# A change to a kernel

A Trainium2 kernel in Tile. Each change is traced through the code before it is run; then its result is given, and at the end why.

## The inputs

From the reference program:

~~~python
D_MODEL = 1024
BATCH = 1
SEQ = 1024
DEPTH = 1
N_MEM = 256
A_HEADS = 4
A_HEAD_DIM = 64
A_V_DIM = 2 * A_HEAD_DIM
B_GROUPS = ((128, 1), (512, 4), (2048, 16))
B_HEADS_PER_GROUP = 4
B_HEAD_DIM = 128
C_HEADS = 4
C_HEAD_DIM = 128
N_BRANCHES = 3
BRANCH_WIDTH = 512
D_FF = -(-8 * D_MODEL // (3 * 256)) * 256
Q_BLOCK = 128
EPS = 1e-6
ALIBI_MAX_BIAS = 8.0
A_QK_COLS = A_HEADS * 2 * A_HEAD_DIM
A_V_COLS = A_HEADS * A_V_DIM
B_COLS = len(B_GROUPS) * B_HEADS_PER_GROUP * B_HEAD_DIM
C_Q_COLS = C_HEADS * C_HEAD_DIM
IN_SIZES = (A_QK_COLS, A_QK_COLS, A_V_COLS, B_COLS, B_COLS, B_COLS, C_Q_COLS)
D_IN = sum(IN_SIZES)
DEPTH_2 = 2
MEM_LEN = 256
HEAD_DIM = 64
N_MIX_HEADS = D_MODEL // HEAD_DIM
N_MEM_HEADS = 4
N_TOK_HEADS = N_MIX_HEADS - N_MEM_HEADS
TOK_WIDTH = N_TOK_HEADS * HEAD_DIM
MEM_WIDTH = N_MEM_HEADS * HEAD_DIM
MIX_WIDTH = TOK_WIDTH + MEM_WIDTH
Q_LORA = 384
KV_LORA = 256
QK_NOPE = 64
QK_ROPE = 32
V_DIM = HEAD_DIM
QK_DIM = QK_NOPE + QK_ROPE
CONV_W = 4
def setup_inputs(seed=0):
    out = dict(first_inputs(seed))
    for name, value in second_inputs(seed + 1).items():
        if name != "x":
            out[name + "_2"] = value
    return out
def setup_inputs(seed=0):
    import zlib
    import numpy as np
    out = dict(_drawn_inputs(seed))
    spreads = {}
    factors = {'norm_mix': 3.367,
     'b_gate': 8.0,
     'a_q_norm': 5.952,
     'a_k_norm': 6.366,
     'a_lambda_k1': 8.0,
     'a_lambda_q2': 8.0,
     'a_subln': 6.578,
     'b_q_norm': 8.0,
     'b_k_norm': 8.0,
     'mem_norm': 8.0,
     'c_q_norm': 8.0,
     'c_k_norm': 8.0,
     'norm_ffn': 3.95,
     'mem_2': 3.108,
     'mla_q_norm_2': 8.0,
     'mla_w_uq_2': 2.713,
     'mla_kv_norm_2': 8.0,
     'lru_conv_b_2': 6.271,
     'lru_b_rgate_2': 64.0,
     'lru_b_igate_2': 64.0,
     'w_mem_kv_2': 2.995,
     'ln_g_2': 3.972,
     'ln_b_2': 3.506}
    for name, (base, spread) in spreads.items():
        noise = np.random.default_rng([zlib.crc32(name.encode()), seed]).standard_normal(out[name].shape)
        drawn = base * np.exp(spread * noise) if base else spread * noise
        out[name] = __import__('jax').numpy.asarray(drawn.astype(out[name].dtype))
    for name, factor in factors.items():
        out[name] = (out[name] * factor).astype(out[name].dtype)
    return out
~~~

## The kernel

This version passes the check below. Parts that the changes do not touch are left out, as marked.

~~~python
import math
from contextlib import contextmanager
from itertools import chain, islice
import concourse.bass as bass
import concourse.tile as tile
from concourse import mybir
from concourse.masks import make_identity
F32 = mybir.dt.float32
F32R = mybir.dt.float32r
F16 = mybir.dt.float16
I32 = mybir.dt.int32
AF = mybir.ActivationFunctionType
ALU = mybir.AluOpType
AX = mybir.AxisListType
PSUM = bass.MemoryType.PSUM
DRAM = bass.MemoryType.DRAM
P = 128
T = 1024
D = 1024
NTB = T // P
DFF = 2816
EPS = 1e-6
ALPHA = 4.0 ** 0.25
LAMBDA_INIT = 0.8 - 0.6 * math.exp(-0.3 * 0)
SLOPES_A = [2.0 ** (-8.0 * i / 4) for i in range(1, 5)]
SLOPES_B = [2.0 ** (-8.0 * i / 12) for i in range(1, 13)]
DILATION = [1, 4, 16]
MASKED = -(2.0 ** 100)
INV_FREQ = [
    float.fromhex(s)
    for s in (
        "0x1.0000000000000p+0", "0x1.1feb340000000p-1", "0x1.43d1360000000p-2", "0x1.6c310e0000000p-3",
        "0x1.99999a0000000p-4", "0x1.ccab860000000p-5", "0x1.030dc40000000p-5", "0x1.235a720000000p-6",
        "0x1.47ae140000000p-7", "0x1.7089380000000p-8", "0x1.9e7c6e0000000p-9", "0x1.d22a500000000p-10",
        "0x1.0624de0000000p-10", "0x1.26d42c0000000p-11", "0x1.4b96be0000000p-12", "0x1.74eea60000000p-13",
    )
]
def two_pi_parts(n, bits):
    from fractions import Fraction
    two_pi = Fraction(6283185307179586476925286766559005768394, 10 ** 39)
    parts = []
    for i in range(n):
        e = math.floor(math.log2(float(two_pi)))
        q = Fraction(2) ** (e - bits + 1)
        v = (two_pi // q) * q if i < n - 1 else Fraction(float(two_pi))
        parts.append(float(v))
        two_pi -= v
    return parts
class Kernel:
    def __init__(self, tc, ins, out):
        self.tc, self.nc, self.I, self.out = tc, tc.nc, ins, out
        self.n = 0
    BASE = {"wr": 2, "wh": 4, "wl": 4, "st1": 10, "st2": 8, "st4": 8, "st8": 4, "st8i": 1, "st12": 2, "lw": 1}
    PHASES = [
        {"pa": 9, "pe": 6, "px": 2, "hl": 2, "nm": 2, "sq": 2, "oa": 1, "bb": 1, "bst": 3, "bcs": 2, "gt": 2, "ev": 3},
        {"pa": 9, "pe": 8, "px": 4, "nm": 2, "sq": 1, "ev": 4},
        {"ct": 10, "u": 4, "hl": 8, "nm": 2, "ev": 2, "rp": 1, "kr": 2},
        {"pb": 8, "e": 2, "u": 4, "hl": 3, "nm": 2, "ev": 2, "av": 1},
        {"pb": 7, "u": 8, "gb": 2, "hl": 2, "nm": 4, "ev": 3, "bns": 2, "av": 1},
    ]
    BANKS = [
        {"mm": 3, "sc": 2, "tr": 2, "pv": 1},
        {"mm": 6, "tr": 2},
        {"mm": 5, "tr": 2, "pv": 1},
        {"mm": 1, "sc": 2, "tr": 2, "pv": 1},
        {"mm": 3, "sc": 1, "tr": 2, "pv": 1},
    ]
    @contextmanager
    def phase(self, i):
        with self.tc.tile_pool(name=f"p{i}", bufs=1) as self.work, self.tc.tile_pool(
            name=f"ps{i}", bufs=1, space=PSUM
        ) as self.psp:
            self.bufs, self.banks = self.PHASES[i], self.BANKS[i]
            yield
    def name(self, s):
        self.n += 1
        return f"{s}{self.n}"
    def sb(self, tag, shape, dtype=F32):
        pool, bufs = (self.base, self.BASE) if tag in self.BASE else (self.work, self.bufs)
        return pool.tile(list(shape), dtype, name=self.name(tag), tag=tag, bufs=bufs[tag])
    def pa(self, shape=(P, 1024), dtype=F32):
        return self.sb("pa", shape, dtype)
    def pb(self, shape=(P, 1024), dtype=F32):
        return self.sb("pb", shape, dtype)
    def pe(self, shape=(P, 1024), dtype=F32):
        return self.sb("pe", shape, dtype)
    def px(self, shape=(P, 1024), dtype=F32):
        return self.sb("px", shape, dtype)
    def hl(self):
        t = self.sb("hl", (P, 2, 512), F32R)
        return t, t[:, 0, :], t[:, 1, :]
    def ev(self, shape=(P, 512), dtype=F32):
        return self.sb("ev", shape, dtype)
    def t2(self, name):
        return self.tp.tile([P, 4, 512], F32R, name=self.name(name), tag="t2", bufs=8)
    def st(self, n):
        return self.sb(f"st{n}", (P, n))
    def ps(self, tag):
        return self.psp.tile([P, 512], F32, name=self.name(tag), tag=tag, bufs=self.banks[tag])
    def ps2(self, tag):
        return self.psp.tile([P, 1024], F32, name=self.name(tag), tag=tag, bufs=self.banks[tag])
    def scratch(self, shape, s="scr"):
        nm = self.name(s)
        return self.dram.tile(list(shape), F32, name=nm, tag=nm)
    def dma(self, out, in_):
        self.nc.sync.dma_start(out=out, in_=in_)
    def split(self, h, l, src, scale=None):
        nc = self.nc
        if scale is None:
            nc.scalar.copy(h, src)
            nc.vector.tensor_sub(l, src, h.bitcast(F32))
        else:
            nc.scalar.activation(out=h, in_=src, func=AF.Copy, scale=scale)
            nc.vector.scalar_tensor_tensor(
                out=l, in0=src, scalar=scale, in1=h.bitcast(F32), op0=ALU.mult, op1=ALU.subtract
            )
    def weights(self, parts, a, b, eng=None):
        n = a * b
        ts = [self.sb(tag, (P, 1024), dt) for tag, dt in (("wr", F32), ("wh", F32R), ("wl", F32R))]
        raw, hi, lo = [t[:, :n].rearrange("p (a b) -> p a b", a=a) for t in ts]
        for dst, src in parts:
            self.dma(dst(raw), src)
        self.nc.scalar.copy(ts[1][:, :n], ts[0][:, :n])
        (eng or self.weight_lo).tensor_tensor(
            out=ts[2][:, :n], in0=ts[0][:, :n], in1=ts[1][:, :n].bitcast(F32), op=ALU.subtract
        )
        return hi, lo
    def slab(self, w, c0, n=128):
        k = w.shape[0] // P
        h, l = self.weights([(lambda t: t, w.rearrange("(k p) m -> p k m", p=P)[:, :, c0:c0 + n])], k, n)
        return [(h[:, i, :], l[:, i, :]) for i in range(k)]
    def pieces(self, w, c0, n, eng=None):
        k = w.shape[0] // P
        out = []
        for i in range(0, k, 2):
            m = min(2, k - i)
            src = w[i * P:(i + m) * P, c0:c0 + n].rearrange("(k p) m -> p k m", p=P)
            h, l = self.weights([(lambda t: t, src)], m, n, eng)
            out += [(h[:, j, :], l[:, j, :]) for j in range(m)]
        return out
    def mm3(self, out, pairs):
        terms = [t for (ah, al), (bh, bl) in pairs for t in ((ah, bh), (ah, bl), (al, bh))]
        self.mmf(out, terms)
    def mmw(self, out, pairs, side, first):
        if not first:
            return self.mm3(out, pairs)
        head, tail = [], []
        for (ah, al), (bh, bl) in pairs:
            head += [(ah, bh), (al, bh) if side else (ah, bl)]
            tail.append((ah, bl) if side else (al, bh))
        self.mmf(out, head + tail)
    def mmf(self, out, pairs, stop=True):
        n = len(pairs)
        for i, (a, b) in enumerate(pairs):
            self.nc.tensor.matmul(out, lhsT=a, rhs=b, start=(i == 0), stop=(stop and i == n - 1))
    def rstd(self, ss, n, d):
        nc = self.nc
        r = self.st(n)
        nc.gpsimd.tensor_scalar(r, ss, 1.0 / d, EPS, op0=ALU.mult, op1=ALU.add)
        nc.gpsimd.tensor_tensor(out=r, in0=r, in1=self.neghalf.to_broadcast([P, n]), op=ALU.pow)
        return r
    def row_rstd(self, x, d):
        ss = self.st(2)
        for i in range(2):
            junk = self.sb("sq", (P, 512))
            self.nc.scalar.activation(
                out=junk[:, :d // 2], in_=x[:, i * d // 2:(i + 1) * d // 2], func=AF.Square, accum_out=ss[:, i:i + 1]
            )
        s1 = self.st(1)
        self.nc.gpsimd.tensor_tensor(out=s1, in0=ss[:, 0:1], in1=ss[:, 1:2], op=ALU.add)
        return self.rstd(s1, 1, d)
    def transpose4(self, srcs, rows=P):
        ps = self.ps("tr")
        for j, s in enumerate(srcs):
            self.nc.tensor.transpose(ps[:rows, j * P:(j + 1) * P], s, self.ident)
        return ps
    def to_fm(self, src, dst, tb):
        for half in range(2):
            ps = self.transpose4([src[:, (half * 4 + j) * P:(half * 4 + j + 1) * P] for j in range(4)])
            v = ps.rearrange("p (c t) -> p c t", c=4)
            h, l = dst(half, tb)
            self.split(h, l, v)
    def constants(self):
        nc, c, I = self.nc, self.cst, self.I
        self.ident = c.tile([P, P], F32, name="ident")
        make_identity(nc, self.ident)
        self.neghalf = c.tile([P, 1], F32, name="neghalf")
        nc.gpsimd.memset(self.neghalf, -0.5)
        self.base_e = c.tile([P, 1], F32, name="base_e")
        nc.gpsimd.memset(self.base_e, math.e)
        self.ident_r = c.tile([P, P], F32R, name="ident_r")
# ... lines 192 to 197 left out
        self.mask_r = c.tile([P, P], F32R, name="mask_r")
        nc.vector.tensor_copy(self.mask_r, m)
    def small_constants(self):
        nc, c, I = self.nc, self.cst, self.I
# ... lines 202 to 211 left out
        self.neglam = c.tile([P, 1], F32, name="neglam")
        nc.vector.tensor_sub(self.neglam, ex[:, 1:2], ex[:, 0:1])
        nc.vector.tensor_scalar(self.neglam, self.neglam, LAMBDA_INIT, None, op0=ALU.subtract)
        g = c.tile([P, 6], F32, name="gains")
# ... lines 216 to 220 left out
        self.gk = c.tile([P, 3], F32, name="gk")
# ... lines 222 to 226 left out
        self.g_sub = c.tile([P, 1], F32, name="g_sub")
        self.dma(self.g_sub, I["a_subln"].rearrange("o d -> d o"))
        nc.vector.tensor_scalar(self.g_sub, self.g_sub, 1.0 - LAMBDA_INIT, None, op0=ALU.mult)
        self.hb_gate = c.tile([P, 24], F32, name="hb_gate")
        self.dma(self.hb_gate, I["b_gate"].rearrange("o (c p) -> p (o c)", p=P))
        nc.vector.tensor_scalar(self.hb_gate, self.hb_gate, 0.5, None, op0=ALU.mult)
        self.gains_mla = c.tile([P, 5], F32, name="gains_mla")
        self.dma(self.gains_mla[:, 0:3], I["mla_q_norm_2"].rearrange("o (c p) -> p (o c)", p=P))
        self.dma(self.gains_mla[:, 3:5], I["mla_kv_norm_2"].rearrange("o (c p) -> p (o c)", p=P))
    def rope_tables(self):
        nc, c = self.nc, self.cst
        self.cos = c.tile([P, NTB, 16], F32, name="cos")
        self.sin2 = c.tile([P, NTB, 2, 16], F32, name="sin2")
# ... lines 240 to 266 left out
        out = self.sb("nm", (P, 512))
# ... lines 268 to 287 left out
        nc, I = self.nc, self.I
# ... lines 289 to 296 left out
                ps = self.ps("mm")
# ... lines 298 to 309 left out
    def mem_kv_2(self):
        I = self.I
# ... lines 312 to 315 left out
        for layer in range(2):
# ... lines 317 to 319 left out
                ps = self.ps("mm")
# ... lines 321 to 329 left out
                ps = self.ps("mm")
# ... lines 331 to 335 left out
    def make_hT(self):
        nc, I = self.nc, self.I
        self.hT = [self.tp.tile([P, 4, T], F32R, name=self.name("hT"), tag="t4", bufs=4) for _ in range(4)]
        gain = self.pa()
        for tb in range(NTB):
# ... lines 341 to 352 left out
    def hT_lhs(self, k, tb, g):
        out = []
        for t in (self.hT[k // 4], self.hT[2 + k // 4]):
            t = t[:, k % 4, :]
            if g == 0:
                out.append(t[:, tb * P:(tb + 1) * P])
            elif g == 1:
                r, j = tb // 2, tb % 2
                out.append(t.rearrange("p (i r) -> p r i", r=4)[:, r, j * P:(j + 1) * P])
            else:
                out.append(t.rearrange("p (i r) -> p r i", r=8)[:, tb, :])
        return tuple(out)
    def hT_rhs(self, k, th):
        return tuple(t[:, k % 4, th * 512:(th + 1) * 512] for t in (self.hT[k // 4], self.hT[2 + k // 4]))
    def in_proj(self, c0, g, evac, w=None):
        w = w or self.pieces(self.I["w_in"][0], c0, 512)
        for tb in range(NTB):
            ps = self.ps("mm")
            self.mmw(ps, [(self.hT_lhs(k, tb, g), w[k]) for k in range(8)], 1, tb == 0)
            evac(tb, ps)
    def gates(self):
        nc, I = self.nc, self.I
        self.gate_s = [[self.scratch([P, 512], "gate") for _ in range(2)] for _ in range(24)]
        for c in range(24):
            w = self.slab(I["w_gate"][0], c * P)
            for th in range(2):
                ps = self.ps("mm")
                self.mmw(ps, [(w[k], self.hT_rhs(k, th)) for k in range(8)], 0, th == 0)
                t = self.sb("gt", (P, 512))
                nc.scalar.activation(out=t, in_=ps, func=AF.Tanh, scale=0.5, bias=self.hb_gate[:, c:c + 1])
                self.dma(self.gate_s[c][th], t)
            yield
    def evac_qk(self, dst, nh, hd, scale):
        def f(tb, ps):
            n = self.head_norm(ps, nh, hd)
            tp = self.transpose4([n[:, j * P:(j + 1) * P] for j in range(4)])
            t, h, l = self.hl()
            self.split(h, l, tp, scale=scale)
            for i in range(2):
                self.dma(
                    dst[:, i, :, tb * P:(tb + 1) * P].rearrange("h p t -> p h t"),
                    t[:, i, :].bitcast(F32).rearrange("p (h t) -> p h t", h=4),
                )
        return f
    def evac_v(self, dst):
        def f(tb, ps):
            t = self.ev()
            self.nc.vector.tensor_copy(t, ps)
            self.dma(dst[tb * P:(tb + 1) * P, :], t)
        return f
    def proj_a(self, w0):
        self.aq = self.scratch([4, 2, P, T], "aq")
        self.ak = self.scratch([4, 2, P, T], "ak")
        self.av = self.scratch([T, 512], "av")
        self.in_proj(0, 0, self.evac_qk(self.aq, 8, 64, None), w0)
        self.in_proj(512, 0, self.evac_qk(self.ak, 8, 64, self.gk[:, 0:1]))
        self.in_proj(1024, 0, self.evac_v(self.av))
# ... lines 410 to 486 left out
                on = self.sb("nm", (P, 4, P))
# ... lines 488 to 491 left out
    def store_out(self, branch, chunk, th, src, scale):
        t, h, l = self.hl()
        self.split(h, l, src, scale=scale)
        self.dma(self.outT[branch][th][:, :, chunk, :], t.bitcast(F32))
    def proj_c(self):
        self.cq = self.scratch([4, 2, P, T], "cq")
        self.in_proj(6144, 0, self.evac_qk(self.cq, 4, 128, None))
    def softmax_rows(self, tiles, e, scale):
        nc = self.nc
        nm, l, r = self.st(4), self.st(4), self.st(4)
        n = 4 // len(tiles)
        for i, ps in enumerate(tiles):
# ... lines 504 to 551 left out
            def f(tb, ps):
                n = self.head_norm(ps, 4, 128)
                tp = self.transpose4([n[:, j * P:(j + 1) * P] for j in range(4)])
                t = self.ev()
                if scale is None:
                    self.nc.scalar.copy(t, tp)
                else:
                    self.nc.scalar.activation(out=t, in_=tp, func=AF.Copy, scale=scale)
                self.dma(
                    dst[:, :, tb * P:(tb + 1) * P].rearrange("h p t -> p h t"), t.rearrange("p (h t) -> p h t", h=4)
                )
# ... lines 563 to 574 left out
        pattern, base = [([[0, 1], [1, 256]], -64), ([[-128, 2], [1, 256]], 0), ([[0, 1], [1, 128]], 0)][g]
# ... lines 576 to 588 left out
    def token_rows(self, ap, g, th):
        if g == 0:
            return ap[th * 512:(th + 1) * 512, :].rearrange("(t p) c -> p t c", p=P)
        if g == 1:
            return ap.rearrange("(j p r) c -> p r j c", p=P, r=4)[:, 2 * th:2 * th + 2]
        return ap.rearrange("(p r) c -> p r c", r=8)[:, 4 * th:4 * th + 4]
# ... lines 595 to 666 left out
                o = self.sb("ev", (P, 4, P))
# ... lines 668 to 675 left out
        for th in range(2):
# ... lines 677 to 685 left out
        for tb in range(NTB):
# ... lines 687 to 727 left out
        nc, I = self.nc, self.I
        gain = self.pa()
        self.dma(gain, I["norm_ffn"][0:1, :].to_broadcast([P, D]))
        self.h2T, self.x1 = [], []
        for th in range(2):
# ... lines 733 to 750 left out
                    ps = self.ps("mm")
# ... lines 752 to 756 left out
                        acc = self.sb("nm", (P, 512))
# ... lines 758 to 771 left out
                    ps = self.ps("mm")
# ... lines 773 to 783 left out
    def fm_rhs(self, x, k, th):
        t = x[th]
        return t[k // 4][:, k % 4, :], t[2 + k // 4][:, k % 4, :]
    def fm_lhs(self, x, k, tb):
        c = slice(tb % 4 * P, (tb % 4 + 1) * P)
        t = x[tb // 4]
        return t[k // 4][:, k % 4, c], t[2 + k // 4][:, k % 4, c]
    def ffn(self):
        nc, I = self.nc, self.I
        groups = [(0, 4), (4, 4), (8, 4), (12, 4), (16, 3), (19, 3)]
        self.xres = [self.scratch([P, D], "xres") for _ in range(NTB)]
        for gi, (c0, n) in enumerate(groups):
            acts = []
            for c in range(c0, c0 + n):
# ... lines 798 to 800 left out
                for th in range(2):
                    pg, pu = self.ps("mm"), self.ps("mm")
                    self.mmw(pg, [(wg[k], self.fm_rhs(self.h2T, k, th)) for k in range(8)], 0, th == 0)
                    s = self.ev()
                    nc.scalar.activation(out=s, in_=pg, func=AF.Silu)
                    self.mmw(pu, [(wu[k], self.fm_rhs(self.h2T, k, th)) for k in range(8)], 0, th == 0)
                    nc.vector.tensor_tensor(out=s, in0=s, in1=pu, op=ALU.mult)
                    cols = slice(th * 512, (th + 1) * 512)
                    self.split(ah[:, cols], al[:, cols], s)
                acts.append((ah, al))
            last = gi == len(groups) - 1
            if last:
                self.xT = [[self.t2("xT") for _ in range(4)] for _ in range(2)]
            for ch in range(2):
                w = self.pieces(I["w_ffn_down"][0, c0 * P:(c0 + n) * P], ch * 512, 512)
                for tb in range(NTB):
                    ps = self.ps("mm")
                    c = slice(tb * P, (tb + 1) * P)
                    self.mmw(ps, [((acts[k][0][:, c], acts[k][1][:, c]), w[k]) for k in range(n)], 1, tb == 0)
                    xc = self.x1[tb][:, ch * 512:(ch + 1) * 512]
                    nc.vector.tensor_tensor(out=xc, in0=xc, in1=ps, op=ALU.add)
                    if last and ch == 1:
                        self.finish_x(self.x1[tb], tb)
    def finish_x(self, x, tb):
        self.dma(self.xres[tb], x)
        hT, c = self.xT[tb // 4], slice(tb % 4 * P, (tb % 4 + 1) * P)
        self.to_fm(x, lambda half, _: (hT[half][:, :, c], hT[2 + half][:, :, c]), tb)
    def fm_proj(self, w, c0, evac, ths=(0, 1)):
        s = self.slab(w, c0)
        for th in ths:
            ps = self.ps("mm")
            self.mmw(ps, [(s[k], self.fm_rhs(self.xT, k, th)) for k in range(8)], 0, th == ths[0])
            evac(th, ps)
    def gate_2(self, w, c0, ths=(0, 1)):
        nc = self.nc
        for c in range(8):
            def f(th, ps, c=c):
                t = self.ev()
                nc.scalar.activation(out=t, in_=ps, func=AF.Tanh, scale=0.5)
                nc.vector.scalar_tensor_tensor(out=t, in0=t, scalar=1.0, in1=ps, op0=ALU.add, op1=ALU.mult)
                self.dma(self.sg[c][th], t)
            self.fm_proj(w, c0 + c * P, f, ths)
            yield
    def q_mem_2(self, w, c0, ths=(0, 1)):
        for c in range(2):
            def f(th, ps, c=c):
                t, h, l = self.hl()
                self.split(h, l, ps)
                self.dma(
                    self.qm[:, c * P:(c + 1) * P, th * 512:(th + 1) * 512].rearrange("i p t -> p i t"), t.bitcast(F32)
                )
            self.fm_proj(w, c0 + c * P, f, ths)
            yield
    def stacked_pv(self, es, v, kcs, dst):
        nc = self.nc
        pv = self.ps("pv")
        for i, (kc, t0) in enumerate(kcs):
            tp = self.ps("tr")
            for t in range(t0, 4):
                nc.tensor.transpose(tp[:, t * P:(t + 1) * P], es[t][:, kc * P:(kc + 1) * P], self.ident)
            _, ph, pl = self.hl()
            c = slice(t0 * P, 512)
            self.split(ph[:, c], pl[:, c], tp[:, c])
            nc.tensor.matmul(pv[:, c], lhsT=v[:, kc, :], rhs=ph[:, c], start=(i == 0), stop=False)
            nc.tensor.matmul(pv[:, c], lhsT=v[:, kc, :], rhs=pl[:, c], start=False, stop=(i == len(kcs) - 1))
        o = self.sb("av", (P, 512))
        nc.scalar.copy(o[0:64], pv[64:128])
        nc.vector.tensor_tensor(out=o[0:64], in0=o[0:64], in1=pv[0:64], op=ALU.add)
        self.dma(dst, o[0:64])
    def mem_attn_2(self, layer, th):
        nc = self.nc
        for hd in range(4):
            page, v = self.pb(dtype=F32R), self.sb("nm", (P, 2, P), F32R)
            q, k1, k2 = page[:, 0:512], page[:, 512:768], page[:, 768:1024]
            rows = slice(hd * 64, hd * 64 + 64)
            for i in range(2):
                half, other = slice(i * 64, i * 64 + 64), slice(64 - i * 64, 128 - i * 64)
                self.dma(q[half].bitcast(F32), self.qm[i, rows, th * 512:(th + 1) * 512])
                self.dma(k1[half].bitcast(F32), self.mk[layer][i, rows, :])
                self.dma(k2[other].bitcast(F32), self.mk[layer][i, rows, :])
            self.dma(
                v.bitcast(F32), self.mv[layer][:, hd].rearrange("(k p) i e -> p k (i e)", p=P)
            )
            ps = self.ps2("sc")
            for t in range(4):
                c = slice(t * P, (t + 1) * P)
                self.mmf(ps[:, t * 256:(t + 1) * 256], [(q[:, c], k1), (q[:, c], k2)])
            e = self.sb("u", (P, 4, 256))
            self.softmax_rows([ps], e, 64 ** -0.5)
            self.stacked_pv(
                [e[:, t, :] for t in range(4)], v, [(0, 0), (1, 0)],
                self.tok[6 + hd // 2][th][hd % 2 * 64:hd % 2 * 64 + 64, :],
            )
            yield
    def mix_out(self, layer, ths, tok, sg, xres, final):
        nc, I = self.nc, self.I
        if ths[0] == 0:
            self.gb = [self.sb("gb", (P, D)) for _ in range(2)]
            self.dma(self.gb[0], I["ln_g_2"][layer:layer + 1, :].to_broadcast([P, D]))
            self.dma(self.gb[1], I["ln_b_2"][layer:layer + 1, :].to_broadcast([P, D]))
        y, u = {}, {}
        order = (6, 7, 0, 1, 2, 3, 4, 5)
        for ch in range(2):
            w = None
            for th in ths:
                if ch == 0:
                    y[th] = [self.t2("y") for _ in range(4)]
                    for c in order:
                        a, b = self.ev(), self.sb("nm", (P, 512))
                        self.dma(a, tok[c][th])
                        self.dma(b, sg[c][th])
                        nc.vector.tensor_tensor(out=a, in0=a, in1=b, op=ALU.mult)
                        self.split(y[th][c // 4][:, c % 4, :], y[th][2 + c // 4][:, c % 4, :], a, scale=0.5)
                        yield
                    u[th] = [self.sb("u", (P, D)) for _ in range(4)]
                    for t in range(4):
                        self.dma(u[th][t], xres[th * 4 + t])
                w = w or self.pieces(I["w_out_2"][layer], ch * 512, 512, nc.vector)
                if ch == 1 and not final:
                    self.xT[th] = [self.t2("xT") for _ in range(4)]
                for t in range(4):
                    tb = th * 4 + t
                    ps = self.ps("mm")
                    c = slice(t * P, (t + 1) * P)
                    self.mmw(ps, [
                        ((y[th][k // 4][:, k % 4, c], y[th][2 + k // 4][:, k % 4, c]), w[k]) for k in order
                    ], 1, t == 0 and th == ths[0])
                    uc = u[th][t][:, ch * 512:(ch + 1) * 512]
                    nc.vector.scalar_tensor_tensor(out=uc, in0=uc, scalar=ALPHA, in1=ps, op0=ALU.mult, op1=ALU.add)
                    if ch == 1:
                        self.layer_norm(u[th][t])
                        if final:
                            self.dma(self.out[0, tb * P:(tb + 1) * P, :], u[th][t])
                        else:
                            self.finish_x(u[th][t], tb)
                    yield
    def layer_norm(self, u):
        nc = self.nc
        bs = self.sb("bns", (P, 2, nc.vector.BN_STATS_DIM))
        for i in range(2):
            nc.vector.bn_stats(out=bs[:, i, :], in_=u[:, i * 512:(i + 1) * 512])
        mv = self.st(2)
        nc.vector.bn_aggr(out=mv, in_=bs)
        r = self.rstd(mv[:, 1:2], 1, 1.0)
        nc.vector.tensor_scalar(u, u, mv[:, 0:1], r, op0=ALU.subtract, op1=ALU.mult)
        nc.vector.tensor_tensor(out=u, in0=u, in1=self.gb[0], op=ALU.mult)
        nc.gpsimd.tensor_tensor(out=u, in0=u, in1=self.gb[1], op=ALU.add)
    def rope(self, out, x, tb, nh):
        nc = self.nc
        halves = lambda t: t.rearrange("p h (a b) -> p h a b", a=2)
        cos = self.cos[:, tb].unsqueeze(1).unsqueeze(1).to_broadcast([P, nh, 2, 16])
        tmp = self.sb("rp", (P, nh, 32))
        for i in range(2):
            nc.vector.tensor_tensor(
                out=tmp[:, :, i * 16:i * 16 + 16], in0=x[:, :, 16 - i * 16:32 - i * 16],
                in1=self.sin2[:, tb, i].unsqueeze(1).to_broadcast([P, nh, 16]), op=ALU.mult,
            )
        nc.vector.tensor_tensor(out=halves(out), in0=halves(x), in1=cos, op=ALU.mult)
        nc.vector.tensor_tensor(out=out, in0=out, in1=tmp, op=ALU.add)
    def mla_in(self):
        nc, I = self.nc, self.I
        w_in = I["mla_w_in_2"][0]
        self.kr = self.scratch([2, 32, T], "kr")
        cT = [tuple(self.sb("ct", (P, T), F32R) for _ in range(2)) for _ in range(5)]
        for part, (c0, n, nch, g0) in enumerate(((0, 384, 3, 0), (384, 288, 2, 3))):
# ... lines 966 to 973 left out
                    ps = self.ps("mm")
                    self.mmw(ps[:, :n], [(self.fm_lhs(self.xT, k, tb), w[k]) for k in range(8)], 1, tb == 0)
                    sq = self.sb("nm", (P, 512))
# ... lines 977 to 1000 left out
        nc, I = self.nc, self.I
# ... lines 1002 to 1012 left out
                ps = self.ps("mm")
# ... lines 1014 to 1024 left out
                ps = self.ps("mm")
# ... lines 1026 to 1039 left out
                    ps = self.ps("mm")
# ... lines 1041 to 1057 left out
    def mla_attn(self, th):
        nc = self.nc
        nk = 512 * (th + 1)
        for hd in range(12):
            q = self.pb((P, 2, 512), F32R)[0:96]
            if th == 0:
                kk = self.pb((P, 2, 512), F32R)
                k = [kk[0:96, i, :] for i in range(2)]
            else:
                k = [self.pb(dtype=F32R)[0:96] for _ in range(2)]
            v = self.pb((P, nk // P, P), F32R)
            self.dma(
                q.bitcast(F32), self.qT[:, hd * 96:(hd + 1) * 96, th * 512:(th + 1) * 512].rearrange("i p t -> p i t")
            )
            for i in range(2):
                self.dma(k[i][0:64].bitcast(F32), self.kT[i, hd * 64:hd * 64 + 64, :nk])
                self.dma(k[i][64:96].bitcast(F32), self.kr[i, :, :nk])
            self.dma(v.bitcast(F32), self.vS[:nk, hd].rearrange("(k p) i e -> p k (i e)", p=P))
            es = []
            if th == 1:
                unit = self.sb("e", (P, 3328))
            for t in range(4):
                tb = th * 4 + t
                n = (tb + 1) * P
                qc = slice(t * P, (t + 1) * P)
                if th == 1:
                    e0 = t * 512 + t * (t + 1) // 2 * P
                    e = unit[:, e0:e0 + n]
                else:
                    if t % 2 == 0:
                        ep = self.sb("u", (P, 2, 512))
                    e = ep[:, t % 2, :]
                if th == 1 or t % 2 == 0:
                    ps = self.ps2("sc")
                off = 0 if th == 1 else t % 2 * 512
                for lo in range(0, n, 512):
                    hi = min(n, lo + 512)
                    self.mmf(ps[:, off + lo:off + hi], [
                        (q[:, 0, qc], k[0][:, lo:hi]), (q[:, 0, qc], k[1][:, lo:hi]), (q[:, 1, qc], k[0][:, lo:hi]),
                    ], hi < n)
                nc.tensor.matmul(
                    ps[:, off + n - P:off + n], lhsT=self.ident_r, rhs=self.mask_r, start=False, stop=True
                )
                m, l = self.st(1), self.st(1)
                nc.vector.tensor_reduce(out=m, in_=ps[:, off:off + n], axis=AX.X, op=ALU.max, negate=True)
                nc.scalar.activation(out=e[:, :n], in_=ps[:, off:off + n], func=AF.Exp, bias=m, accum_out=l)
                r = self.st(1)
                nc.vector.reciprocal(r, l)
                if t % 2 == 0:
                    nc.gpsimd.tensor_tensor(out=e[:, :n], in0=e[:, :n], in1=r.to_broadcast([P, n]), op=ALU.mult)
                else:
                    nc.vector.tensor_scalar(e[:, :n], e[:, :n], r, None, op0=ALU.mult)
                es.append(e)
            self.stacked_pv(
                es, v, [(kc, max(0, kc - 4 * th)) for kc in range(4 * th + 4)],
                self.tok[hd // 2][th][hd % 2 * 64:hd % 2 * 64 + 64, :],
            )
            yield
    def lru_constants(self):
        nc, I, c = self.nc, self.I, self.cst
        v6 = lambda ap: ap.rearrange("o (c p) -> p (o c)", p=P)
        self.cw = c.tile([P, 4, 6], F32, name="conv_w")
        for t in range(4):
            self.dma(self.cw[:, t, :], v6(I["lru_conv_w_2"][0, t:t + 1, :]))
        lc = c.tile([P, 6, 6], F32, name="lru_c")
# ... lines 1123 to 1146 left out
        self.u_tail = c.tile([P, 6, 3], F32, name="u_tail")
        nc.vector.memset(self.u_tail, 0.0)
        self.h_tail = c.tile([P, 6], F32, name="h_tail")
        nc.vector.memset(self.h_tail, 0.0)
        self.gw = self.scratch([P, 6, 4, P], "gw")
        for g, k in enumerate(("lru_w_rgate_2", "lru_w_igate_2")):
            raw, h, l = (self.sb("u", (P, 6, P), dt) for dt in (F32, F32R, F32R))
            nc.gpsimd.memset(raw, 0.0)
            for j in range(2):
                b = slice(j * 64, j * 64 + 64)
                self.dma(raw[b, :, b], I[k][0].rearrange("(c j) a b -> j a c b", j=2)[j])
            self.split(h, l, raw)
            self.dma(self.gw[:, :, 2 * g, :], h.bitcast(F32))
            self.dma(self.gw[:, :, 2 * g + 1, :], l.bitcast(F32))
    def lru(self, th):
        nc = self.nc
        w_in = self.I["lru_w_in_2"][0]
        state = []
        for c in range(6):
            col = slice(c, c + 1)
            page, page2 = self.pb(), self.pb()
            xc, dd, tau, ti, u = page[:, :512], page[:, 512:], page2[:, :512], page2[:, 512:], page2[:, 0:515]
            gw = self.sb("nm", (P, 4, P), F32R)
            self.dma(gw.bitcast(F32), self.gw[:, c])
            nc.gpsimd.tensor_copy(u[:, 0:3], self.u_tail[:, c, :])
            def f(th, ps):
                nc.scalar.copy(u[:, 3:515], ps)
                nc.scalar.activation(out=xc, in_=ps, func=AF.Identity, scale=self.cw[:, 3, col], bias=self.conv_b[:, col])
            self.fm_proj(w_in, c * P, f, (th,))
            nc.gpsimd.tensor_copy(self.u_tail[:, c, :], u[:, 512:515])
            for tap in range(3):
                nc.vector.scalar_tensor_tensor(
                    out=xc, in0=u[:, tap:tap + 512], scalar=self.cw[:, tap, col], in1=xc, op0=ALU.mult, op1=ALU.add
                )
            _, xh, xl = self.hl()
            self.split(xh, xl, xc)
            ps2 = self.ps2("sc")
            for g in range(2):
                ps = ps2[:, g * 512:g * 512 + 512]
                self.mm3(ps, [((gw[:, 2 * g, :], gw[:, 2 * g + 1, :]), (xh, xl))])
                if g == 0:
                    t = self.ev()
                    nc.scalar.activation(out=t, in_=ps, func=AF.Tanh, scale=0.5, bias=self.hbr[:, col])
                    nc.scalar.activation(out=tau, in_=t, func=AF.Tanh, scale=self.sp2[:, col], bias=self.sp2[:, col])
                    nc.scalar.activation(out=dd, in_=t, func=AF.Exp, scale=self.nsp4[:, col], bias=self.nsp4[:, col])
                else:
                    nc.scalar.activation(out=ti, in_=ps, func=AF.Tanh, scale=0.5, bias=self.hbi[:, col])
            nc.vector.tensor_scalar(dd, dd, 0.5, 0.5, op0=ALU.mult, op1=ALU.add)
            t = self.ev()
            nc.vector.scalar_tensor_tensor(out=t, in0=tau, scalar=1.0, in1=dd, op0=ALU.add, op1=ALU.mult)
            nc.vector.scalar_tensor_tensor(out=t, in0=t, scalar=2.0, in1=dd, op0=ALU.subtract, op1=ALU.mult)
            nc.vector.scalar_tensor_tensor(out=xc, in0=ti, scalar=1.0, in1=xc, op0=ALU.add, op1=ALU.mult)
            nc.gpsimd.tensor_tensor(out=xc, in0=xc, in1=t, op=ALU.mult)
            nc.vector.tensor_scalar(dd, t, -2.0, -1.0, op0=ALU.mult, op1=ALU.add)
            state.append((c, xc, dd, tau, ti))
            if c % 3 == 2:
                for _, _, _, tau, _ in state:
                    nc.scalar.activation(out=tau, in_=tau, func=AF.Sqrt)
                for c2, xc, dd, tau, hs in state:
                    nc.gpsimd.tensor_tensor(out=xc, in0=xc, in1=tau, op=ALU.mult)
                    nc.vector.tensor_tensor_scan(
                        out=hs, data0=dd, data1=xc, initial=self.h_tail[:, c2:c2 + 1], op0=ALU.mult, op1=ALU.subtract
                    )
                    nc.gpsimd.tensor_copy(self.h_tail[:, c2:c2 + 1], hs[:, 511:512])
                    self.dma(self.tok[c2][th], hs)
                state = []
            yield
    def run(self):
        tc, nc = self.tc, self.nc
        pool = lambda name, **k: tc.tile_pool(name=name, bufs=1, **k)
        with pool("dram", space=DRAM) as self.dram, pool("cst") as self.cst, pool("base") as self.base:
            self.outT = [[self.scratch([P, 2, 4, 512], "outT") for _ in range(2)] for _ in range(3)]
            self.bqkv, self.b_out = {}, {}
            with pool("t4") as self.tp, self.phase(0):
                self.weight_lo = nc.gpsimd
                self.constants()
                w0 = self.make_hT()
                self.small_constants()
                self.proj_a(w0)
                self.proj_c()
                self.mem_kv()
                self.mem_kv_2()
                projs = chain(*(self.proj_b(g) for g in range(3)))
                self.interleave((self.attn_a(), 8), (projs, 9))
                rest = chain(self.attn_c(), *(self.attn_b(g) for g in range(3)), self.combine_b())
                self.interleave((rest, 40), (self.gates(), 24))
            with pool("t2") as self.tp:
                with self.phase(1):
                    self.weight_lo = nc.vector
                    self.merge_and_out()
                    self.ffn()
                self.weight_lo = nc.gpsimd
                self.block_2()
    def interleave(self, *streams):
        live = [[g, n, 0] for g, n in streams]
        while live:
            s = min(live, key=lambda s: s[2] / s[1])
            s[2] += 1
            if next(s[0], self) is self:
                live.remove(s)
    def block_2(self):
        I = self.I
        w0, w1 = I["mla_w_in_2"][0], I["lru_w_in_2"][0]
        halves = lambda n: [[self.scratch([P, 512], n) for _ in range(2)] for _ in range(8)]
        tok0, sg0 = self.tok, self.sg = halves("tok"), halves("sg")
        x0 = self.xres
        run = lambda *g: [None for _ in chain(*g)]
        with self.phase(2):
            self.rope_tables()
            self.lru_constants()
            cT = self.mla_in()
            self.mla_qkv(cT)
        with self.phase(3):
            self.qm = self.scratch([2, 256, T], "qm")
            run(self.q_mem_2(w0, 1696))
            run(self.mla_attn(0), self.mem_attn_2(0, 0), self.mem_attn_2(0, 1), self.mla_attn(1))
            run(self.gate_2(w0, 672))
        with self.phase(4):
            x1 = self.xres = [self.scratch([P, D], "xres") for _ in range(NTB)]
            for th in range(2):
                run(self.mix_out(0, (th,), tok0, sg0, x0, False))
            self.qm = self.scratch([2, 256, T], "qm")
            tok1, sg1 = self.tok, self.sg = halves("tok"), halves("sg")
            gate = self.gate_2(w1, 768)
            run(self.q_mem_2(w1, 1792, (0,)))
            self.interleave((self.lru(0), 6), (islice(gate, 4), 4), (self.mem_attn_2(1, 0), 4))
            run(self.q_mem_2(w1, 1792, (1,)))
            self.interleave((self.lru(1), 6), (gate, 4), (self.mem_attn_2(1, 1), 4))
            run(self.mix_out(1, (0, 1), tok1, sg1, x1, True))
_INS = [
    "x", "mem", "norm_mix", "w_in", "w_gate", "b_gate", "a_q_norm", "a_k_norm", "a_lambda_q1", "a_lambda_k1",
    "a_lambda_q2", "a_lambda_k2", "a_subln", "b_q_norm", "b_k_norm", "mem_norm", "w_mem_kv", "c_q_norm",
    "c_k_norm", "w_branch", "w_out", "norm_ffn", "w_ffn_gate", "w_ffn_up", "w_ffn_down", "mem_2", "positions_2",
    "mla_w_in_2", "mla_q_norm_2", "mla_w_uq_2", "mla_kv_norm_2", "mla_w_ukv_2", "lru_w_in_2", "lru_conv_w_2",
    "lru_conv_b_2", "lru_w_rgate_2", "lru_b_rgate_2", "lru_w_igate_2", "lru_b_igate_2", "lru_lambda_2",
    "w_mem_kv_2", "w_out_2", "ln_g_2", "ln_b_2",
]
def kernel(**inputs):
    import numpy as np
    import concourse.bacc as bacc
    from concourse.bass_utils import run_bass_kernel_spmd
    nc = bacc.Bacc("TRN2", target_bir_lowering=False, num_devices=1)
    arrays, aps = {}, {}
    for name in _INS:
        a = np.ascontiguousarray(inputs[name])
        arrays["in_" + name] = a
        aps[name] = nc.dram_tensor("in_" + name, a.shape, mybir.dt.from_np(a.dtype), kind="ExternalInput").ap()
    out = nc.dram_tensor("out_0", (1, T, D), F32, kind="ExternalOutput").ap()
    with tile.TileContext(nc, schedule_with_timeline_sim=True) as tc:
        Kernel(tc, aps, out).run()
    r = run_bass_kernel_spmd(nc, [arrays], core_ids=[0])
    return r.results[0]["out_0"]
~~~

## The check

Each version is built for the chip and then run in the instruction-level simulator with its race detector on. The run must end, and the outputs must be finite and agree with the reference within bounds. A version can fail by a data race, a semaphore race, a deadlock, NaN or inf, wrong values, a read of memory that it has not written, or a refusal by the build. The simulator fills memory that was never written with NaN and refuses most reads of bytes that still belong to an earlier tile. Tile gives a tile its slot at its first write; tiles of one tag take their slots in the order in which the code first writes them, while other ready work may be reordered; a deadlock over slots is found when the kernel is built.

## Change 1, to the kernel above

~~~diff
--- before.py
+++ after.py
@@ -56,7 +56,7 @@
         {"pa": 9, "pe": 8, "px": 4, "nm": 2, "sq": 1, "ev": 4},
         {"ct": 10, "u": 4, "hl": 8, "nm": 2, "ev": 2, "rp": 1, "kr": 2},
         {"pb": 8, "e": 2, "u": 4, "hl": 3, "nm": 2, "ev": 2, "av": 1},
-        {"pb": 7, "u": 8, "gb": 2, "hl": 2, "nm": 4, "ev": 3, "bns": 2, "av": 1},
+        {"pb": 8, "u": 8, "gb": 2, "hl": 2, "nm": 4, "ev": 3, "bns": 2, "av": 1},
     ]
     BANKS = [
         {"mm": 3, "sc": 2, "tr": 2, "pv": 1},
@@ -129,14 +129,14 @@
         k = w.shape[0] // P
         h, l = self.weights([(lambda t: t, w.rearrange("(k p) m -> p k m", p=P)[:, :, c0:c0 + n])], k, n)
         return [(h[:, i, :], l[:, i, :]) for i in range(k)]
-    def pieces(self, w, c0, n, eng=None):
+    def pieces(self, w, c0, n, eng=None, order=None):
         k = w.shape[0] // P
-        out = []
-        for i in range(0, k, 2):
+        out = {}
+        for i in order or range(0, k, 2):
             m = min(2, k - i)
             src = w[i * P:(i + m) * P, c0:c0 + n].rearrange("(k p) m -> p k m", p=P)
             h, l = self.weights([(lambda t: t, src)], m, n, eng)
-            out += [(h[:, j, :], l[:, j, :]) for j in range(m)]
+            out.update({i + j: (h[:, j, :], l[:, j, :]) for j in range(m)})
         return out
     def mm3(self, out, pairs):
         terms = [t for (ah, al), (bh, bl) in pairs for t in ((ah, bh), (ah, bl), (al, bh))]
@@ -831,16 +831,16 @@
             ps = self.ps("mm")
             self.mmw(ps, [(s[k], self.fm_rhs(self.xT, k, th)) for k in range(8)], 0, th == ths[0])
             evac(th, ps)
-    def gate_2(self, w, c0, ths=(0, 1)):
-        nc = self.nc
-        for c in range(8):
+            yield
+    def gate_2(self, w, c0, cs=range(8), ths=(0, 1)):
+        nc = self.nc
+        for c in cs:
             def f(th, ps, c=c):
                 t = self.ev()
                 nc.scalar.activation(out=t, in_=ps, func=AF.Tanh, scale=0.5)
                 nc.vector.scalar_tensor_tensor(out=t, in0=t, scalar=1.0, in1=ps, op0=ALU.add, op1=ALU.mult)
                 self.dma(self.sg[c][th], t)
-            self.fm_proj(w, c0 + c * P, f, ths)
-            yield
+            yield from self.fm_proj(w, c0 + c * P, f, ths)
     def q_mem_2(self, w, c0, ths=(0, 1)):
         for c in range(2):
             def f(th, ps, c=c):
@@ -849,8 +849,7 @@
                 self.dma(
                     self.qm[:, c * P:(c + 1) * P, th * 512:(th + 1) * 512].rearrange("i p t -> p i t"), t.bitcast(F32)
                 )
-            self.fm_proj(w, c0 + c * P, f, ths)
-            yield
+            yield from self.fm_proj(w, c0 + c * P, f, ths)
     def stacked_pv(self, es, v, kcs, dst):
         nc = self.nc
         pv = self.ps("pv")
@@ -892,48 +891,51 @@
                 self.tok[6 + hd // 2][th][hd % 2 * 64:hd % 2 * 64 + 64, :],
             )
             yield
-    def mix_out(self, layer, ths, tok, sg, xres, final):
-        nc, I = self.nc, self.I
-        if ths[0] == 0:
-            self.gb = [self.sb("gb", (P, D)) for _ in range(2)]
-            self.dma(self.gb[0], I["ln_g_2"][layer:layer + 1, :].to_broadcast([P, D]))
-            self.dma(self.gb[1], I["ln_b_2"][layer:layer + 1, :].to_broadcast([P, D]))
-        y, u = {}, {}
-        order = (6, 7, 0, 1, 2, 3, 4, 5)
-        for ch in range(2):
-            w = None
-            for th in ths:
-                if ch == 0:
-                    y[th] = [self.t2("y") for _ in range(4)]
-                    for c in order:
-                        a, b = self.ev(), self.sb("nm", (P, 512))
-                        self.dma(a, tok[c][th])
-                        self.dma(b, sg[c][th])
-                        nc.vector.tensor_tensor(out=a, in0=a, in1=b, op=ALU.mult)
-                        self.split(y[th][c // 4][:, c % 4, :], y[th][2 + c // 4][:, c % 4, :], a, scale=0.5)
-                        yield
-                    u[th] = [self.sb("u", (P, D)) for _ in range(4)]
-                    for t in range(4):
-                        self.dma(u[th][t], xres[th * 4 + t])
-                w = w or self.pieces(I["w_out_2"][layer], ch * 512, 512, nc.vector)
-                if ch == 1 and not final:
-                    self.xT[th] = [self.t2("xT") for _ in range(4)]
-                for t in range(4):
-                    tb = th * 4 + t
-                    ps = self.ps("mm")
-                    c = slice(t * P, (t + 1) * P)
-                    self.mmw(ps, [
-                        ((y[th][k // 4][:, k % 4, c], y[th][2 + k // 4][:, k % 4, c]), w[k]) for k in order
-                    ], 1, t == 0 and th == ths[0])
-                    uc = u[th][t][:, ch * 512:(ch + 1) * 512]
-                    nc.vector.scalar_tensor_tensor(out=uc, in0=uc, scalar=ALPHA, in1=ps, op0=ALU.mult, op1=ALU.add)
-                    if ch == 1:
-                        self.layer_norm(u[th][t])
-                        if final:
-                            self.dma(self.out[0, tb * P:(tb + 1) * P, :], u[th][t])
-                        else:
-                            self.finish_x(u[th][t], tb)
-                    yield
+    Y_ORDER = (6, 7, 0, 1, 2, 3, 4, 5)
+    def mix_y(self, tok, sg, th, pages=None):
+        nc = self.nc
+        if pages:
+            t = [self.sb(pages, (P, 2, 512), F32R) for _ in range(8)]
+            y = [(t[c // 2][:, c % 2, :], t[4 + c // 2][:, c % 2, :]) for c in range(8)]
+        else:
+            t = [self.t2("y") for _ in range(4)]
+            y = [(t[c // 4][:, c % 4, :], t[2 + c // 4][:, c % 4, :]) for c in range(8)]
+        for c in self.Y_ORDER:
+            a, b = self.ev(), self.sb("nm", (P, 512))
+            self.dma(a, tok[c][th])
+            self.dma(b, sg[c][th])
+            nc.vector.tensor_tensor(out=a, in0=a, in1=b, op=ALU.mult)
+            self.split(*y[c], a, scale=0.5)
+        return y
+    def ln_gains(self, layer):
+        self.gb = [self.sb("gb", (P, D)) for _ in range(2)]
+        for t, k in zip(self.gb, ("ln_g_2", "ln_b_2")):
+            self.dma(t, self.I[k][layer:layer + 1, :].to_broadcast([P, D]))
+    def mix_u(self, xres, th):
+        u = [self.sb("u", (P, D)) for _ in range(4)]
+        for t in range(4):
+            self.dma(u[t], xres[th * 4 + t])
+        return u
+    def mix_w(self, layer, ch):
+        return self.pieces(self.I["w_out_2"][layer], ch * 512, 512, self.nc.vector, (6, 0, 2, 4))
+    def mix_out(self, w, y, u, th, ch, first, final):
+        nc = self.nc
+        if ch == 1 and not final:
+            self.xT[th] = [self.t2("xT") for _ in range(4)]
+        for t in range(4):
+            tb = th * 4 + t
+            ps = self.ps("mm")
+            c = slice(t * P, (t + 1) * P)
+            self.mmw(ps, [((y[k][0][:, c], y[k][1][:, c]), w[k]) for k in self.Y_ORDER], 1, first and t == 0)
+            uc = u[t][:, ch * 512:(ch + 1) * 512]
+            nc.vector.scalar_tensor_tensor(out=uc, in0=uc, scalar=ALPHA, in1=ps, op0=ALU.mult, op1=ALU.add)
+            if ch == 1:
+                self.layer_norm(u[t])
+                if final:
+                    self.dma(self.out[0, tb * P:(tb + 1) * P, :], u[t])
+                else:
+                    self.finish_x(u[t], tb)
+            yield
     def layer_norm(self, u):
         nc = self.nc
         bs = self.sb("bns", (P, 2, nc.vector.BN_STATS_DIM))
@@ -1172,7 +1174,7 @@
             def f(th, ps):
                 nc.scalar.copy(u[:, 3:515], ps)
                 nc.scalar.activation(out=xc, in_=ps, func=AF.Identity, scale=self.cw[:, 3, col], bias=self.conv_b[:, col])
-            self.fm_proj(w_in, c * P, f, (th,))
+            yield from self.fm_proj(w_in, c * P, f, (th,))
             nc.gpsimd.tensor_copy(self.u_tail[:, c, :], u[:, 512:515])
             for tap in range(3):
                 nc.vector.scalar_tensor_tensor(
@@ -1261,18 +1263,32 @@
             run(self.q_mem_2(w0, 1696))
             run(self.mla_attn(0), self.mem_attn_2(0, 0), self.mem_attn_2(0, 1), self.mla_attn(1))
             run(self.gate_2(w0, 672))
+            y0 = self.mix_y(tok0, sg0, 0)
         with self.phase(4):
             x1 = self.xres = [self.scratch([P, D], "xres") for _ in range(NTB)]
-            for th in range(2):
-                run(self.mix_out(0, (th,), tok0, sg0, x0, False))
+            self.ln_gains(0)
+            y1 = self.mix_y(tok0, sg0, 1, "pb")
+            for th, y in enumerate((y0, y1)):
+                u = self.mix_u(x0, th)
+                for ch in range(2):
+                    w = self.mix_w(0, ch)
+                    run(self.mix_out(w, y, u, th, ch, True, False))
             self.qm = self.scratch([2, 256, T], "qm")
             tok1, sg1 = self.tok, self.sg = halves("tok"), halves("sg")
-            gate = self.gate_2(w1, 768)
+            gate = self.gate_2(w1, 768, (6, 7, 0, 1, 2, 3))
             run(self.q_mem_2(w1, 1792, (0,)))
-            self.interleave((self.lru(0), 6), (islice(gate, 4), 4), (self.mem_attn_2(1, 0), 4))
+            self.interleave((self.lru(0), 12), (islice(gate, 6), 6), (self.mem_attn_2(1, 0), 4))
             run(self.q_mem_2(w1, 1792, (1,)))
-            self.interleave((self.lru(1), 6), (gate, 4), (self.mem_attn_2(1, 1), 4))
-            run(self.mix_out(1, (0, 1), tok1, sg1, x1, True))
+            self.interleave((self.lru(1), 12), (gate, 6), (self.mem_attn_2(1, 1), 4))
+            self.ln_gains(1)
+            run(self.gate_2(w1, 768, (4, 5), (0,)))
+            run(self.gate_2(w1, 768, (4, 5), (1,)))
+            y0 = self.mix_y(tok1, sg1, 0)
+            y1 = self.mix_y(tok1, sg1, 1)
+            u0, u1 = self.mix_u(x1, 0), self.mix_u(x1, 1)
+            for ch in range(2):
+                w = self.mix_w(1, ch)
+                run(self.mix_out(w, y0, u0, 0, ch, True, True), self.mix_out(w, y1, u1, 1, ch, False, True))
 _INS = [
     "x", "mem", "norm_mix", "w_in", "w_gate", "b_gate", "a_q_norm", "a_k_norm", "a_lambda_q1", "a_lambda_k1",
     "a_lambda_q2", "a_lambda_k2", "a_subln", "b_q_norm", "b_k_norm", "mem_norm", "w_mem_kv", "c_q_norm",
~~~

### Trace

1. The hunks, in order.
 - Phase 4 `pb` goes from 7 to 8 slots.
 - `pieces` gains `order` and returns a dict keyed by k (tags `wr`, `wh`, `wl`).
 - `fm_proj` becomes a generator that yields once per th; `gate_2` gains `cs`; `gate_2` and `q_mem_2` use `yield from`.
 - `mix_out` is split into `mix_y` (tags `ev`, `nm`, and `t2` or `pb`), `ln_gains` (`gb`), `mix_u` (`u`), `mix_w`, and a smaller `mix_out`.
 - `lru` delegates with `yield from`, giving a second yield per c.
 - `block_2` builds `y0` at the end of phase 3 and `y1` in `pb`, uses new interleave counts, and moves gate columns 4 and 5 to the end.

2. Space, phase 4. `pb` 8×4096=32768, `u` 8×4096=32768, `gb` 8192, `hl` 8192, `nm` 4×2048=8192, `ev` 6144, `av` 2048, and `bns`, taken as two 64-byte slots, 128. The sum is 98432 bytes. Phase 3: `pb` 32768, `e` 2×13312=26624, `u` 16384, `hl` 12288, `ev` 4096, `av` 2048. Its `nm` now carries `self.sb("nm", (P, 512))` instead of only (P,2,128), so 2×2048=4096. The sum is 98304. Phase 1 lives beside the same `t2`, `base` and `cst` pools and takes `pa` 36864, `pe` 32768, `px` 16384, `nm` 4096, `sq` 2048, `ev` 8192 = 100352 at the printed default shapes. Both grown phases stay below a phase that already fits. The absolute total cannot be formed, because parts of `cst` and tag `lw` are left out.

3. Is a dict safe where a list stood? Visible readers index: `w[k]` in `in_proj`, `ffn`, `mla_in` and `mix_out`. `w = w or self.pieces(...)` sees a non-empty dict, hence true. With order (6,0,2,4) and k=8, each m is 2 and keys 6,7,0,1,2,3,4,5 are filled, so every k in `Y_ORDER` exists. Row slices reach at most 8·128=1024. An odd k, as in `ffn` with n=3, gives i=0 (m=2) and i=2 (m=1), keys 0 to 2. Any caller inside `merge_and_out`, `proj_b` or the memory projections is left out.

4. Does any caller of `fm_proj` now create a generator and drop it? The printed callers are `gate_2`, `q_mem_2` and `lru`, and all three have `yield from`. `q_mem_2` and the tail gates are drained by `run(...)`, which iterates `chain(*g)`. Calls in the left-out lines cannot be seen.

5. The closure in `lru`. `f` captures `u`, `xc` and `col`, which the c loop rebinds. `evac(th, ps)` runs before the yield, and `lru` is suspended during the yield, so the bindings are those of the same c. PSUM tile `ps` is consumed by `f` before the yield; no `mm` tile is held across it.

6. Interleave counts. `lru` yields 2×6=12. `gate` over six columns and two halves yields 12. `islice(gate, 6)` takes column 6 (th 0, 1), 7 (0, 1) and 0 (0, 1), then ends without pulling a seventh. The second round drains columns 1, 2, 3. Then `(4, 5)` is run for th 0 and for th 1. All sixteen `sg1[c][th]` are written before `mix_y(tok1, sg1, ...)`. `tok1` 0–5 come from `lru`, 6 and 7 from `mem_attn_2`, both halves.

7. Could the extra yield exhaust slots?
 - `pb`: c0, c1 and c2 hold six pages until c=2 ends, where `state = []` follows the last use. `mem_attn_2` takes one page, used wholly inside one step. The peak in code order is 7 of 8. Counting by strict rotation, the first group gives p,p,m,p,p,m,p,p = 8 tiles; the third memory head comes at progress 0.5, after `lru` step 6 has emitted all releases. This closes either way.
 - `nm`: one `gw` held across the yield plus one `v`, of 4.
 - `wh`/`wl`: a gate slab held between its two halves plus an `lru` slab, 2 of 4.
 - `hl`, `ev` and `sc`: taken and finished between yields.
 Tiles of one tag take slots in code order, and code-order live counts never exceed the slots, so the earliest pending instruction can always go on.

8. `t2`, eight slots. At the end of phase 3 the eight old `xT` tiles are live until `gate_2(w0, 672)`. `run(...)` emits all those reads before `mix_y(tok0, sg0, 0)`, so `y0` takes four released slots. In phase 4, th=0, ch=1: `self.xT[0]` takes four more, freed by old `xT[1]`; live are `y0` and new `xT[0]`, 8. For th=1, ch=1, `y0` was last read in th=0 ch=1, so new `xT[1]` fits. At the end, `y0` and `y1` need the `xT` slots; the last readers are `lru(1)`, `gate`, `q_mem_2` and the tail gates, all emitted earlier. Is new `xT` read through a stale list? `finish_x` and `fm_rhs` both look up `self.xT[...]`, which is replaced per th before being written.

9. `y1` in `pb`: eight (P,2,512) float32r tiles. Column c lies at `t[c // 2][:, c % 2, :]` (high) and `t[4 + c // 2]` (low). c=6 goes to t[3], t[7] row 0; c=7 to row 1; c=0 to t[0], t[4]. Every row is written once before the matmuls. All eight slots are held until th=1, ch=1, with no other `pb` use until `lru(0)` and `mem_attn_2(1, 0)`, which follow in code. The split is ScalarE Copy then VectorE on SBUF operands, legal and the same form as before.

10. Remaining values. `u` holds 4 live per half in layer 0 and 8 of 8 in layer 1, after the memory-attention `u` tiles end. `ln_gains(1)` reuses `gb` after the last layer-0 `layer_norm`. `x0` was bound before `self.xres` is replaced, so residuals come from `x0` and `finish_x` stores into `x1`. In layer 1 `w` serves both halves and four `wh` slots hold the four pieces; ch=1 pieces wait for ch=0 matmuls, which come first. `first` only reorders matmul terms; `mmf` still opens each group with `start=(i == 0)`, as the Trainium skill's PSUM page requires of a group's first matmul, and each group of `mix_out` has its own bank.

11. Weighing. No slot count, key, shape or missing write fails in the printed lines; dependencies through DRAM tiles and tile reuse are ordered by the framework. The riskiest new access is `y1` filling all eight `pb` slots beside `y0` in `t2`; it is closed by `{"pb": 8, ...}` and by the layer-0 loop ending before `lru` first writes a page. What is left is an unseen caller using `pieces` as a list or calling `fm_proj` plainly. The forecast is that the version passes.

Verdict before the run: it passes the check (chance of passing: 87 in 100).

### Result

The version passed the check.

## Why change 1 passed

A near version deadlocked:

~~~text
DeadlockException: Deadlock detected!
Tile wh5134_25579 (needed by I-25582, InstTensorCopy from kernel.py::123) is waiting for a slot of tag 'wh' of pool 'base' (bufs=4); all of that tag's slots are held by wh5119_25550, wh5122_25556, wh5125_25562, wh5128_25568.
Tile wr5158_25784 (needed by I-25787, InstDMACopy from kernel.py::106) is waiting for a slot of tag 'wr' of pool 'base' (bufs=2); all of that tag's slots are held by wr5133_25578, wr5146_25694.
Tile nm5174_25896 (needed by I-25898, InstDMACopy from kernel.py::106) is waiting for a slot of tag 'nm' of pool 'p4' (bufs=4); all of that tag's slots are held by nm5132_25575, nm5145_25691, nm5157_25781, nm5172_25889.
[cut]
~~~

From that version to this one:

~~~diff
--- before.py
+++ after.py
@@ -833,7 +833,7 @@
             evac(th, ps)
             yield
-    def gate_2(self, w, c0, ths=(0, 1)):
-        nc = self.nc
-        for c in range(8):
+    def gate_2(self, w, c0, cs=range(8), ths=(0, 1)):
+        nc = self.nc
+        for c in cs:
             def f(th, ps, c=c):
                 t = self.ev()
@@ -1276,19 +1276,18 @@
             self.qm = self.scratch([2, 256, T], "qm")
             tok1, sg1 = self.tok, self.sg = halves("tok"), halves("sg")
-            gate = self.gate_2(w1, 768)
+            gate = self.gate_2(w1, 768, (6, 7, 0, 1, 2, 3))
             run(self.q_mem_2(w1, 1792, (0,)))
-            self.interleave((self.lru(0), 12), (islice(gate, 10), 10), (self.mem_attn_2(1, 0), 4))
+            self.interleave((self.lru(0), 12), (islice(gate, 6), 6), (self.mem_attn_2(1, 0), 4))
             run(self.q_mem_2(w1, 1792, (1,)))
-            lru = self.lru(1)
-            self.interleave((islice(lru, 6), 6), (gate, 6), (self.mem_attn_2(1, 1), 4))
+            self.interleave((self.lru(1), 12), (gate, 6), (self.mem_attn_2(1, 1), 4))
             self.ln_gains(1)
+            run(self.gate_2(w1, 768, (4, 5), (0,)))
+            run(self.gate_2(w1, 768, (4, 5), (1,)))
             y0 = self.mix_y(tok1, sg1, 0)
+            y1 = self.mix_y(tok1, sg1, 1)
             u0, u1 = self.mix_u(x1, 0), self.mix_u(x1, 1)
-            w = self.mix_w(1, 0)
-            self.interleave((lru, 6), (self.mix_out(w, y0, u0, 0, 0, True, True), 4))
-            y1 = self.mix_y(tok1, sg1, 1)
-            run(self.mix_out(w, y1, u1, 1, 0, False, True))
-            w = self.mix_w(1, 1)
-            run(self.mix_out(w, y0, u0, 0, 1, True, True), self.mix_out(w, y1, u1, 1, 1, False, True))
+            for ch in range(2):
+                w = self.mix_w(1, ch)
+                run(self.mix_out(w, y0, u0, 0, ch, True, True), self.mix_out(w, y1, u1, 1, ch, False, True))
 _INS = [
     "x", "mem", "norm_mix", "w_in", "w_gate", "b_gate", "a_q_norm", "a_k_norm", "a_lambda_q1", "a_lambda_k1",
~~~

The place most easily broken is the layer-1 output projection. `mix_w` takes four `wh` slabs, all of `"wh": 4`, and holds them until the matmuls of both halves are done. Any `wh` user whose result the second half needs must therefore be emitted earlier.

Here `self.interleave((self.lru(1), 12), (gate, 6), (self.mem_attn_2(1, 1), 4))` drains `lru`, the tail gates follow, and both `mix_y` calls precede `w = self.mix_w(1, ch)`.

The near version took `w = self.mix_w(1, 0)` with half of `lru(1)` still to run. The message lists holders `wh5119`, `wh5122`, `wh5125`, `wh5128`, three names apart, as `weights` numbers `wr`, `wh`, `wl`. After the last piece, `lru` names two pages, then `gw`, then its slab, which fits `nm5132`, `wr5133` and the waiting `wh5134`.

That slab waits for `run(self.mix_out(w, y1, u1, 1, 0, False, True))`. But `y1` reads `tok1[c][1]`, which that same `lru` writes, so the cycle closes. The `wr` and `nm` waits likely follow from it.

The rule comes from the message: a tile waits while all slots of its tag are held.

On a chip. No chip run of this version is shown, and a pass in the simulator leaves that open.

The trace in hindsight. The forecast was right. Steps 8 and 10 decide it together: step 8 has `lru(1)` and the tail gates emitted earlier, and step 10 sees that "four `wh` slots hold the four pieces". Neither says that no other `wh` user runs while those pieces are held, and step 11 ranks the `pb` pages as riskiest instead.

Step 7 is false in "The peak in code order is 7 of 8". The memory heads run with two or four `lru` pages live, making three or five; the third `lru` column of a group then makes six. The peak is 6.

The pass settles the doubts of steps 2, 3 and 4 about the unseen `cst` total and unseen callers of `pieces` and `fm_proj`, which rested on left-out lines.

To carry over. When weight slabs that fill every slot of a tag are kept for a later consumer, check that nothing emitted between their load and that consumer needs the same tag, above all code that produces the consumer's own input.
